# A change to a kernel

A Trainium2 kernel in raw Bass. Each change is traced through the code before it is run; then its result is given, and at the end why.

## The inputs

From the reference program:

~~~python
D_MODEL = 1024
BATCH = 1
SEQ = 256
DEPTH = 1
CHUNK = 64
N_ATTN_HEADS = 8
HEAD_DIM = 64
D_ATTN = N_ATTN_HEADS * HEAD_DIM
D_LRU = D_MODEL - D_ATTN
N_LRU_BLOCKS = 8
LRU_BLOCK = D_LRU // N_LRU_BLOCKS
CONV_WIDTH = 4
LRU_C = 8.0
N_IDX_HEADS = 8
IDX_DIM = 64
TOPK_MAX = 256
Q_BLOCK = 128
NUM_BUCKETS = 32
MAX_DISTANCE = 128
D_FF = 2816
N_MOD = 9
EPS = 1e-6
SPLIT_SIZES = (D_ATTN, D_ATTN, D_ATTN, N_IDX_HEADS * IDX_DIM, IDX_DIM, N_IDX_HEADS, D_LRU, D_LRU)
D_IN = sum(SPLIT_SIZES)
DEPTH_2 = 2
HGRN_WIDTH = D_MODEL // 4
HGRN_HEADS = HGRN_WIDTH // HEAD_DIM
HGRN_KEY_DIM = HEAD_DIM
HGRN_VAL_DIM = HEAD_DIM
HGRN_KEY_WIDTH = HGRN_HEADS * HGRN_KEY_DIM
HGRN_CHUNK = 64
ATTN_WIDTH = 3 * D_MODEL // 8
ATTN_HEADS = ATTN_WIDTH // HEAD_DIM
DILATED_PAIRS = ((128, 1), (512, 4), (2048, 16))
ATTN_BLOCK = 128
MAX_DISTANCE_2 = 2048
SSM_WIDTH = D_MODEL - HGRN_WIDTH - ATTN_WIDTH
SSM_HEADS = SSM_WIDTH // HEAD_DIM
SSM_GROUPS = 2
SSM_STATE = 128
SSM_CONV = 4
def setup_inputs(seed=0):
    out = dict(first_inputs(seed))
    for name, value in second_inputs(seed + 1).items():
        if name != "x":
            out[name + "_2"] = value
    return out
def setup_inputs(seed=0):
    import zlib
    import numpy as np
    out = dict(_drawn_inputs(seed))
    spreads = {}
    factors = {'lru_conv_b': 3.131,
     'lru_b_a': 8.0,
     'lru_b_i': 8.0,
     'hgrn_norm_w_2': 8.0,
     'q_norm_w_2': 8.0,
     'k_norm_w_2': 8.0,
     'rel_bias_2': 5.023,
     'ssm_conv_b_2': 3.081,
     'ssm_d_2': 8.0,
     'ssm_norm_w_2': 3.837,
     'ffn_norm_w_2': 8.0,
     'peer_w_query_2': 3.271,
     'peer_sub_keys_2': 3.271,
     'peer_down_2': 3.576,
     'peer_up_2': 3.219}
    for name, (base, spread) in spreads.items():
        noise = np.random.default_rng([zlib.crc32(name.encode()), seed]).standard_normal(out[name].shape)
        drawn = base * np.exp(spread * noise) if base else spread * noise
        out[name] = jnp.asarray(drawn.astype(out[name].dtype))
    for name, factor in factors.items():
        out[name] = (out[name] * factor).astype(out[name].dtype)
    return out
~~~

## The kernel

This version passes the check below. Parts that the changes do not touch are left out, as marked.

~~~python
from contextlib import ExitStack
import math
import numpy as np
import concourse.bass as bass
from concourse import mybir
AF = mybir.ActivationFunctionType
ALU = mybir.AluOpType
AX = mybir.AxisListType
F32 = mybir.dt.float32
F32R = mybir.dt.float32r
U32 = mybir.dt.uint32
T = 256
D = 1024
# ... lines 14 to 16 left out
NSPLIT = 3
# ... lines 18 to 25 left out
STAGES = ("ffn1", "mix1", "ffn2", "hyb0", "peer0", "hyb1", "peer1")
N_TILES = {"ffn": 3 * NFF, "mix": 33, "hyb": 36, "peer": 264}
FIRST = {}
for _s in STAGES:
# ... lines 30 to 51 stand in the diff
    "mix1": (("recurrence", (4, 9, 10, 12, 13, 14, 15, 16, 17, 18, 19, 20, 21, 22, 23)), ("select", tuple(range(9, 21))),
             ("rows", (17, 19, 20, 22)), ("attention", (21, 22, 23, 24, 25, 25, 25, 26, 26, 27, 27))),
    "ffn2": (("ada", tuple(range(48))), ("rows", (47, 49, 50, 52))),
    "hyb": (("levels", tuple(range(4, 16))), ("norms0", (7, 9)), ("norms1", (9, 11)), ("norms2", (11, 13)),
            ("attention", (14, 16, 17, 18, 19, 20, 21, 22, 23, 24, 25, 26)), ("decays", (11, 12, 13, 14, 15)),
            ("hgrn", (20, 21, 22)), ("gates", (23, 23, 24, 24, 24, 26, 26, 27, 27)),
            ("conv", (21, 21, 23, 23, 25, 25, 26)), ("ssm", (27, 28, 29, 30, 31))),
# ... lines 59 to 65 stand in the diff
    "mix_act": ("mix_qi", "mix_ki", "mix_xl", "wi_copy", "mix_gl", "mix_q", "mix_k", "mix_v"),
    "hyb_act": ("hyb_sigmoid", "hyb_lf", "hyb_q", "hyb_qk", "qk_square", "dt_copy", "hyb_av", "hyb_vh", "hyb_raw", "hyb_xp", "hyb_z"),
# ... lines 68 to 82 left out
def low_engine(k):
    stage = [s for s in STAGES if FIRST[s] <= k][-1]
    for end, engines in LOWS[stage if stage in LOWS else kind_of(stage)]:
# ... lines 86 to 92 stand in the diff
def flat(a):
    return a.rearrange("p c t -> p (c t)")
def by_rows(heads, per):
    even, odd = list(range(0, heads, 2)), list(range(1, heads, 2))
    return [(even[i:i + per], odd[i:i + per]) for i in range(0, len(even), per)]
def half(h):
# ... lines 99 to 111 left out
class Signals:
# ... lines 113 to 121 left out
    def tick(self, kind, *key, by=1):
        name = SEMAPHORE.get(kind, kind)
        self.now[name] = n = self.now.get(name, 0) + by
        assert self.value.setdefault((kind, key), n) == n, (kind, key)
        return self.sem(kind), by
# ... lines 127 to 131 left out
class Memory:
    def __init__(self, nc, ctx, cols, consts):
# ... lines 134 to 138 left out
        self.at, self.end = 0, COLS
        self.raw = [self.get(1024) for _ in range(NRAW)]
        self.hi = [self.get(1024) for _ in range(NSPLIT)]
        self.lo = [self.get(1024) for _ in range(NSPLIT)]
        self.x_at = self.at
        self.x = self.get3(2, D)
# ... lines 145 to 149 left out
        self.mod = self.get(72)
        self.lb, self.sp4, self.nw = self.get(12), self.get(4), self.get(4)
        self.scales = self.get3(3, 8)
        self.work_at = self.at
        self.xn_at = self.at + 64 * T
        self.hole = self.xn_at
# ... lines 156 to 161 stand in the diff
        self.n_small, self.names = {}, {}
        self.dram = None
    def tensor(self, at, n):
        self.n += 1
        return self.nc.alloc_sbuf_tensor_at(f"sb{self.n}", [128, n], F32, offset=self.base + 4 * at)[:, :]
    def get(self, n):
        if self.hole is not None and self.at < self.hole + 2 * D and self.at + n > self.hole:
            self.at = self.hole + 2 * D
        at = self.at
        self.at += -(-n // 8) * 8
        assert self.at <= self.end, (self.at, n)
# ... lines 173 to 175 left out
    def begin(self, at, end=COLS):
        self.at, self.end = at, end
# ... lines 178 to 185 left out
    def col(self, name, k=0, n=1):
        o = self.cols[name] + k
        return self.par[:, o:o + n]
# ... lines 189 to 278 left out
    hole, M.hole = M.hole, None
# ... lines 280 to 283 left out
    M.hole = hole
# ... lines 285 to 291 left out
    M.hole = None
# ... lines 293 to 300 left out
    M.hole = hole
# ... lines 302 to 305 left out
        self.nc, self.dram, self.tiles = nc, dram, tiles
        self.S = Signals(nc, ctx)
        self.M = Memory(nc, ctx, cols, consts)
        self.place = {s: PLACES[kind_of(s)](self.M, s) for s in STAGES}
        self.banks = [ctx.enter_context(nc.psum_tensor(f"bank{k}", [128, 512], F32))[:, :] for k in range(8)]
        self.bank = {}
class Lane:
    own = None
    def __init__(self, e, K):
        self.e, self.K, self.S, self.M = e, K, K.S, K.M
# ... lines 316 to 319 left out
    def wait_ge(self, kind, *key):
        if self.S.counting:
            return
        name, v = SEMAPHORE.get(kind, kind), self.S.value[kind, key]
        if self.met.get(name, 0) < v:
            self.met[name] = v
            self.e.wait_ge(self.S.sem(kind), v)
# ... lines 327 to 338 left out
    def split(self):
        self.n_split += 1
        self.hi(self.n_split - 1)
        self.low(self.n_split - 1)
    def ahead(self, n=NSPLIT):
        while n and self.n_split - self.i < NSPLIT and self.n_split < TILES:
            self.split()
            n -= 1
# ... lines 347 to 368 left out
        for _ in range(n):
# ... lines 370 to 384 left out
    def ada_tile(self):
        pass
    def after_mod(self, j):
        self.wait_ge("mod", j, 0)
        self.wait_ge("scale", j + 1, 0)
# ... lines 390 to 401 left out
            self.wait_ge("sum", self.s, t, m)
# ... lines 403 to 409 stand in the diff
        return self.K.bank["turned", self.s, name, i % n][:, 256 * (i // n):256 * (i // n) + 256]
    def column(self, name, k):
        M, l = self.M, self.name[-1]
        if name == "x":
            return M.col(("attn_norm" if kind_of(self.name) == "hyb" else "ffn_norm") + l, k)
        if name == "att":
            return M.col("attn_out_g", k)
        if name == "attention":
            return None
        return M.col("hgrn_norm" + l, 0) if name == "hgrn" else M.col("ssm_norm" + l, k - 5)
    def split_dest(self, name):
        m, M = self.m, self.M
# ... lines 422 to 450 left out
    def end(self):
        pass
class Tensor(Lane):
# ... lines 454 to 456 left out
    def take(self):
        bank, freed = self.free.pop(0)
        for event in freed:
            self.wait_ge(*event)
        return bank
    def give(self, bank, *freed):
        self.free.append((bank, freed))
# ... lines 464 to 484 left out
        M = self.M
# ... lines 486 to 492 left out
        M, k = self.M, self.taken()
# ... lines 494 to 503 left out
        bank = self.take()
        self.K.bank[name] = bank
# ... lines 506 to 509 left out
        M, banks = self.M, [self.take() for _ in range(2)]
        self.K.bank[name] = banks
# ... lines 512 to 528 left out
    def contract(self, n, freed, lead=3):
# ... lines 530 to 551 left out
        for m in range(2):
            for i in range(lead):
# ... lines 554 to 556 left out
                elif i == lead - 1:
                    x.then_inc(*self.S.tick("sum", self.s, 1, 0))
        for t in range(2):
            for m in range(2):
                self.give(banks[t][m], (freed, self.s, t, m))
    def start(self):
        M, e = self.M, self.e
        self.wait_ge("c_in")
        self.wait_ge("c_ones")
        for m in range(2):
            bank = self.take()
            self.K.bank["c", m] = bank
# ... lines 569 to 576 stand in the diff
        bank = self.take()
        self.K.bank["rows", self.s] = bank
# ... lines 579 to 581 left out
        self.give(bank, ("gate_row", self.s))
    def lines(self):
        for i, n in enumerate((8, 6)):
            l = self.m.line[i]
            yield
            bank = self.take()
# ... lines 588 to 592 left out
            self.give(bank, ("line_act", 0) if i == 0 else ("line_dve", 1))
            yield
            yield
# ... lines 596 to 601 stand in the diff
        for j in range(NFF):
            bank = self.take()
# ... lines 604 to 606 left out
            self.give(bank, ("hidden", self.s, j))
# ... lines 608 to 610 left out
        s, K, M = self.s, self.K, self.M
# ... lines 612 to 654 left out
        M, m, e = self.M, self.m, self.e
# ... lines 656 to 670 left out
        for _ in range(8):
            yield
        bank = self.take()
# ... lines 674 to 706 left out
        M, m, e, K = self.M, self.m, self.e, self.K
# ... lines 708 to 713 left out
        bank = self.take()
# ... lines 715 to 786 left out
        bank = self.take()
# ... lines 788 to 796 left out
        M, m = self.M, self.m
# ... lines 798 to 832 left out
        M, m, e = self.M, self.m, self.e
        bank = self.take()
# ... lines 835 to 862 left out
        bank = self.take()
# ... lines 864 to 881 left out
        M, m, e, s = self.M, self.m, self.e, self.s
# ... lines 883 to 917 left out
        M, m, s = self.M, self.m, self.s
# ... lines 919 to 944 left out
        M, m, e, s = self.M, self.m, self.e, self.s
# ... lines 946 to 971 left out
        bank = self.take()
# ... lines 973 to 985 left out
        M, m, s = self.M, self.m, self.s
# ... lines 987 to 1002 left out
class Scalar(Lane):
    own = "act_own"
    def hi(self, k):
        M = self.M
        self.wait_ge("w%d" % (k % NRAW), k)
        if k >= NSPLIT:
            self.wait_ge("tile", k - NSPLIT)
# ... lines 1010 to 1026 stand in the diff
        for m in halves:
            c = slice(512 * m, 512 * (m + 1))
            if s:
                self.wait_ge("x_new", s - 1, t, m)
                self.after_xn()
            else:
                self.wait_ge("x_in")
            self.e.activation(M.xn[:, t, c], M.x[:, t, c], AF.Square, scale=1.0 / 32, accum_out=ss[:, m:m + 1]).then_inc(
                *self.S.tick("square", s, "x", t, m))
# ... lines 1036 to 1047 stand in the diff
    def plain(self, name, chunks):
        s, hi = self.s, self.split_dest(name)[0]
        n = -(-len(chunks) // 2)
        for i, k in enumerate(chunks):
# ... lines 1052 to 1055 left out
            self.e.activation(rr(hi[k]), self.turned_chunk(name, i, n), AF.Copy,
                              scale=1.0 if column is None else column).then_inc(*self.S.tick("feature", s, name, k))
    def features(self):
        if self.s:
            self.ahead()
            self.fence()
# ... lines 1062 to 1076 stand in the diff
        yield
        self.wait_ge("gate_turned", self.s)
        self.e.activation(self.m.row[0:8, 0:128], self.K.bank["rows", self.s][0:8, 0:128], AF.Copy).then_inc(
# ... lines 1080 to 1083 left out
    def gated_residual(self):
        m, s = self.m, self.s
        def square(t, h):
            self.after_sum(t, h)
            self.e.activation(m.tmp[:, t, 2 + h], self.K.bank["sums", s][t][h], AF.Square, scale=1.0 / 32,
                              accum_out=self.M.tiny(self.name, f"y_ss{t}", 2)[:, h:h + 1]).then_inc(
# ... lines 1090 to 1106 left out
    def vectors(self):
        M, e = self.M, self.e
        l1, l2, l3 = (M.tiny("ffn1", "lam%d" % i, 4) for i in (1, 2, 3))
        e.activation(l1, M.col("lru_lambda", 0, 4), AF.Abs).then_inc(*self.mark())
        self.settle()
        e.activation(l2, l1, AF.Exp, scale=-1.0).then_inc(*self.mark())
        self.settle()
        e.activation(l3, l2, AF.Ln, bias=1.0).then_inc(*self.S.tick("softplus"))
        yield
        for i in range(2):
            x = M.tiny("ffn1", "low%d" % i, 2)
            self.wait_ge("lower", i)
            e.activation(x, x, AF.Exp).then_inc(*self.S.tick("lower_exp", i))
        yield
        yield
    def lines(self):
# ... lines 1123 to 1125 left out
        self.e.activation(l.line[0:8, :], self.K.bank["line", 0][0:8, 0:384], AF.Copy).then_inc(*self.S.tick("line_act", 0))
# ... lines 1127 to 1131 left out
    def hidden(self, j):
# ... lines 1133 to 1136 left out
        self.e.activation(m.sg[j % 3], self.K.bank["hidden", s, j][:, 0:256], AF.Silu).then_inc(*self.S.tick("silu", s, j))
        self.wait_ge("hidden", s, j)
# ... lines 1139 to 1149 stand in the diff
        self.tasks = {"rows": self.rows()}
        if self.s == 0:
# ... lines 1152 to 1161 left out
    def attention(self, heads):
        m, s, M, K = self.m, self.s, self.M, self.K
        groups, parts = score_groups(heads), turn_parts(heads)
        def exps(g):
            t, lists = groups[g]
            mx, sums = M.tiny(self.name, f"mx{t}", heads), M.tiny(self.name, f"sums{t}", heads)
            for h in sorted(lists[0] + lists[1]):
                p = m.p[h, t]
                self.wait_ge("biased", s, h, t)
                self.e.activation(p, p, AF.Exp, scale=-1.0, bias=mx[:, h:h + 1], accum_out=sums[:, h:h + 1]).then_inc(
                    *self.S.tick("exp", s, h, t))
        def copy(j):
# ... lines 1174 to 1177 left out
            self.e.activation(m.pt[j % 3][:, 0:w], K.bank["turn", s, j][:, 0:w], AF.Copy).then_inc(*self.S.tick("pt", s, j))
        return exps, copy
    def recurrence(self):
        M, m, e = self.M, self.m, self.e
# ... lines 1182 to 1184 left out
        for c in range(4):
            bank = self.K.bank["lru_gate", c]
            self.wait_ge("lru_gate", c)
            e.activation(m.rg[:, c], bank[:, 0:256], AF.Sigmoid, bias=M.col("lru_b_a", c)).then_inc(*self.mark())
            e.activation(m.ig[:, c], bank[:, 256:512], AF.Sigmoid, bias=M.col("lru_b_i", c)).then_inc(*self.S.tick("lru_i", c))
# ... lines 1190 to 1194 left out
        for c in range(4):
            e.activation(m.th[:, c], m.rg[:, c], AF.Tanh, scale=v8[:, c:c + 1]).then_inc(*self.S.tick("lru_tanh", c))
        yield
        e.preload_act_table_set("natural_log_exp_and_others")
        for c in range(4):
            e.activation(m.aa[:, c], m.rg[:, c], AF.Exp, scale=m8[:, c:c + 1]).then_inc(*self.S.tick("lru_a", c))
# ... lines 1201 to 1207 left out
        e.activation(m.th, m.th, AF.Exp, scale=0.5).then_inc(*self.S.tick("lru_mult"))
# ... lines 1209 to 1218 left out
        e.activation(rs, self.K.bank["lru_norm"][:, 0:256], AF.Ln, scale=1.0 / 512, bias=M.const("eps")).then_inc(
            *self.S.tick("lru_ln"))
        self.wait_ge("lru_ln")
        e.activation(rs, rs, AF.Exp, scale=-0.5).then_inc(*self.S.tick("lru_rs"))
        yield
        for c in range(4):
            self.wait_ge("lru_scaled", c)
            e.activation(rr(m.rec_hi[:, c]), m.xc[:, c], AF.Copy).then_inc(*self.S.tick("lru_hi", c))
        yield
    def mix_attention(self):
        m, s = self.m, self.s
        exps, copy = self.attention(8)
        def square(t):
            self.wait_ge("attended", s, t)
            self.e.activation(m.bm[t].rearrange("p h s -> p (h s)")[:, 0:512], m.at[:, t], AF.Square,
                              accum_out=self.M.tiny("mix1", f"att_ss{t}")).then_inc(*self.S.tick("square", s, "att", t))
# ... lines 1235 to 1254 left out
    def recurrent(self, i):
        M, m, e, bank = self.M, self.m, self.e, self.K.bank["xl", i]
# ... lines 1257 to 1259 left out
        for c in range(2 * i, 2 * i + 2):
            x = e.activation(m.xc[:, c], bank[:, 256 * (c % 2):256 * (c % 2) + 256], AF.Identity,
                             scale=M.col("lru_conv_w", 12 + c), bias=M.col("lru_conv_b", c))
        x.then_inc(*self.S.tick("mix_xl", i))
    def mix(self):
        M, m, e, K, dram = self.M, self.m, self.e, self.K, self.K.dram
# ... lines 1266 to 1275 left out
        bank = K.bank["ki",]
# ... lines 1277 to 1293 left out
        for i in range(4):
            dst = (m.qT, m.kT)[i // 2]
            self.two(dst[:, 2 * (i % 2):2 * (i % 2) + 2], ("mix_q", i) if i < 2 else ("mix_k", i), ("qk", i),
                     scale=0.125 if i < 2 else 1.0)
# ... lines 1298 to 1337 left out
        self.e.activation(rs, rs, AF.Exp, scale=-0.5).then_inc(*self.S.tick("norm_rs", s, i))
# ... lines 1339 to 1362 left out
        M, m, e, s = self.M, self.m, self.e, self.s
# ... lines 1364 to 1368 left out
        e.activation(e1, e1, AF.Exp, scale=-1.0).then_inc(*self.mark())
# ... lines 1370 to 1400 left out
        M, m, s, e = self.M, self.m, self.s, self.e
# ... lines 1402 to 1416 left out
    def hyb(self, l):
        M, m, e, K, s, dram = self.M, self.m, self.e, self.K, self.s, self.K.dram
# ... lines 1419 to 1452 left out
        for i in SSM_PAIRS:
# ... lines 1454 to 1458 left out
            for c in range(i, i + n):
                x = e.activation(m.ax[:, c], bank[:, 256 * (c - i):256 * (c - i + 1)], AF.Identity,
                                 scale=M.col(f"ssm_conv_w{l}", 21 + c), bias=M.col(f"ssm_conv_b{l}", c))
# ... lines 1462 to 1464 left out
        for t in range(2):
            e.activation(m.sz[:, t, 128:384], K.bank["z", s][t][:, 0:256], AF.Silu).then_inc(*self.S.tick("hyb_z", s, t))
# ... lines 1467 to 1475 left out
    def search(self):
        m, s = self.m, self.s
        for t in range(2):
# ... lines 1479 to 1486 left out
            self.e.activation(m.keep[:, :, 128 * t:128 * (t + 1)],
                              self.K.bank["found", s, t][:, 0:384].rearrange("p (j t) -> p j t", j=3), AF.Copy).then_inc(
                *self.S.tick("kept", s, t))
            yield
    def gates(self):
        m, s = self.m, self.s
        def store(g):
# ... lines 1494 to 1497 left out
            self.e.activation(c[:, k:], bank[:, k:], AF.Copy).then_inc(*self.S.tick("gates_copy", s, g))
# ... lines 1499 to 1527 left out
    def up(self, n):
# ... lines 1529 to 1535 left out
        self.e.activation(rr(flat(m.his[peer_ring(n)])), flat(m.C[:, 4 * n:4 * n + 4]), AF.Copy).then_inc(
            *self.S.tick("up_hi", s, n))
    def peer(self, l):
        M, m, e, K, s, dram = self.M, self.m, self.e, self.K, self.s, self.K.dram
        self.features()
        e.dma_start(dram["save"], M.x).then_inc(*self.S.tick("x_saved", s, by=16))
        e.dma_start(m.sk, dram["sub_keys"][l]).then_inc(*self.S.tick("sk_in", s, by=16))
# ... lines 1543 to 1555 left out
        def part(j):
            if j == 4:
                self.after_tile(136 + 3)
                self.wait_ge("x_saved", s)
                e.dma_start(M.x, dram["save"]).then_inc(*self.S.tick("x_back", s, by=16))
# ... lines 1561 to 1565 left out
class Vector(Lane):
    own = "dve_own"
    def low(self, k):
        M = self.M
        if LOW[k] == "dve":
            self.wait_ge("hi", k)
            self.e.tensor_tensor(rr(M.lo[k % NSPLIT]), M.raw[k % NRAW], M.hi[k % NSPLIT], ALU.subtract).then_inc(
                *self.S.tick("lo_dve", k))
    def start(self):
        self.e.memset(self.M.c_ones[0:1, :], 1.0).then_inc(*self.S.tick("c_ones"))
# ... lines 1576 to 1582 stand in the diff
            self.wait_ge("silu_c", m)
        self.wait_ge("ada%d" % ada_slot(n), n)
        self.e.tensor_tensor_reduce(w, w, M.sc, 1.0, 0.0, ALU.mult, ALU.add, M.mod[:, o:o + 1]).then_inc(
            *self.S.tick("ada_dve", n))
        if n >= ADA_FIRST and o % 8 == 7:
            self.wait_ge("ada_dve", n)
            self.modulation(o // 8, 0, 8)
# ... lines 1590 to 1596 stand in the diff
            self.e.scalar_tensor_tensor(M.scales[:, i, k:k + n], m, 1.0, M.col(name, k, n), ALU.add, ALU.mult).then_inc(
                *self.S.tick("scale", j, k))
# ... lines 1599 to 1606 left out
        M = self.M
# ... lines 1608 to 1616 left out
    def shifted(self):
        M, s, f = self.M, self.s, self.m.f
# ... lines 1619 to 1622 left out
        for k in range(8):
# ... lines 1624 to 1630 left out
            if s and k == 4:
                self.split()
# ... lines 1633 to 1649 stand in the diff
        n = -(-len(chunks) // 2)
        for i, k in enumerate(chunks):
# ... lines 1652 to 1658 left out
    def features(self):
        if kind_of(self.name) in ("hyb", "peer"):
            self.ahead()
            self.plain("x", list(range(8)))
        else:
            self.shifted()
    def rows(self):
        M, j = self.M, SHIFT[self.name] + 2
        name, factor = POST[self.name]
        self.wait_ge("mod", j, 0)
# ... lines 1669 to 1674 left out
    def gated_residual(self):
        M, m, s, e = self.M, self.m, self.s, self.e
        def times(t, h):
            self.wait_ge("square", s, "y", t, h)
            self.wait_ge("row_in", s)
            e.tensor_tensor(m.tmp[:, t, h], self.K.bank["sums", s][t][h], m.row[:, 512 * h:512 * (h + 1)], ALU.mult).then_inc(
# ... lines 1681 to 1703 left out
    def residual(self):
        M, s = self.M, self.s
        def add(t, h):
# ... lines 1707 to 1710 left out
            self.e.tensor_tensor(x, self.K.bank["sums", s][t][h], x, ALU.add).then_inc(*self.S.tick("x_new", s, t, h))
# ... lines 1712 to 1723 left out
    def vectors(self):
        M, e = self.M, self.e
        for l in range(2):
            e.tensor_scalar(M.nw[:, 2 * l:2 * l + 1], M.col(f"q_norm{l}"), 0.125, None, op0=ALU.mult)
            e.tensor_scalar(M.nw[:, 2 * l + 1:2 * l + 2], M.col(f"k_norm{l}"), 1.0, None, op0=ALU.mult).then_inc(*self.mark())
        self.nw_done = self.n_own
        l3, l4 = M.tiny("ffn1", "lam3", 4), M.tiny("ffn1", "lam4", 4)
        e.tensor_scalar(l4, M.col("lru_lambda", 0, 4), -1.0, 0.0, op0=ALU.mult, op1=ALU.max).then_inc(*self.mark())
        yield
        self.wait_ge("softplus")
# ... lines 1734 to 1736 left out
        e.tensor_scalar(M.sp4, l4, 4.0, None, op0=ALU.mult).then_inc(*self.mark())
# ... lines 1738 to 1745 left out
        for i in range(2):
            self.wait_ge("lower_exp", i)
# ... lines 1748 to 1763 left out
        for _ in range(4):
# ... lines 1765 to 1772 left out
    def hidden(self, j):
# ... lines 1774 to 1780 left out
        self.wait_ge("hidden_hi", s, j)
# ... lines 1782 to 1793 stand in the diff
        if self.s == 0:
# ... lines 1795 to 1804 left out
    def attention(self, heads, bias):
        m, s, M, K, e = self.m, self.s, self.M, self.K, self.e
# ... lines 1807 to 1815 left out
        def attended(t, out):
            inv = M.tiny(self.name, f"inv{t}", heads)
            self.wait_ge("exp", s, heads - 1, t)
            e.reciprocal(inv, M.tiny(self.name, f"sums{t}", heads)).then_inc(*self.mark())
# ... lines 1820 to 1827 left out
        M, m, e = self.M, self.m, self.e
# ... lines 1829 to 1851 left out
    def recurrence(self):
        M, m, e = self.M, self.m, self.e
        v8, m8 = M.tiny("mix1", "v8", 4), M.tiny("mix1", "m8", 4)
        self.settle(self.sp4_done)
        e.tensor_scalar(v8, M.sp4, 2.0, None, op0=ALU.mult)
# ... lines 1857 to 1898 left out
        for c in range(4):
            e.scalar_tensor_tensor(m.xc[:, c], m.rg[:, c], M.col("lru_out_g", c), m.th[:, 0], ALU.mult, ALU.mult).then_inc(
# ... lines 1901 to 1906 left out
        M, m, s, e = self.M, self.m, self.s, self.e
# ... lines 1908 to 1923 left out
        for _ in range(3):
# ... lines 1925 to 1933 left out
        M, m, e, K = self.M, self.m, self.e, self.K
# ... lines 1935 to 1962 left out
        M, m, e, s, K = self.M, self.m, self.e, self.s, self.K
# ... lines 1964 to 2025 left out
        M, m, s, l = self.M, self.m, self.s, int(self.name[-1])
# ... lines 2027 to 2058 left out
        M, m, e, s, l = self.M, self.m, self.e, self.s, self.name[-1]
# ... lines 2060 to 2088 left out
        M, m, e, s = self.M, self.m, self.e, self.s
# ... lines 2090 to 2102 left out
        M, m, e, s, l = self.M, self.m, self.e, self.s, self.name[-1]
# ... lines 2104 to 2114 left out
        M, m, e, s, K = self.M, self.m, self.e, self.s, self.K
# ... lines 2116 to 2152 left out
        M, m, s = self.M, self.m, self.s
# ... lines 2154 to 2173 left out
    def best_of_keys(self, t, h):
        m, e, s, g = self.m, self.e, self.s, h // 2
        bank = self.K.bank["keys", s, t, g]
# ... lines 2177 to 2184 left out
        first = self.n_own - 1
# ... lines 2186 to 2197 left out
    def search(self):
        M, m, e, s = self.M, self.m, self.e, self.s
        iota16 = M.const("iota")[:, 0:16]
        e8, r8 = M.tiny(self.name, "e8", 8), M.tiny(self.name, "r8", 8)
        for t in range(2):
# ... lines 2203 to 2215 left out
            for h0 in range(0, 8, 2):
# ... lines 2217 to 2222 left out
                first = self.n_own - 1
# ... lines 2224 to 2279 left out
        M, m, e, s = self.M, self.m, self.e, self.s
# ... lines 2281 to 2346 left out
class Gpsimd(Lane):
    own = "pool_own"
    def low(self, k):
        M = self.M
        if LOW[k] == "pool":
            self.wait_ge("hi", k)
            self.e.tensor_tensor(rr(M.lo[k % NSPLIT]), M.raw[k % NRAW], M.hi[k % NSPLIT], ALU.subtract).then_inc(
                *self.S.tick("lo_pool", k))
    def start(self):
        M, e, dram = self.M, self.e, self.K.dram
# ... lines 2357 to 2371 stand in the diff
        self.e.tensor_tensor(r, v, half if n == 1 else half.to_broadcast([128, n]), ALU.pow).then_inc(*self.S.tick("rstd", *key))
    def root(self, s, t):
        self.rstd(self.norm_of(s, f"x_r{t}"), self.norm_of(s, f"x_v{t}"), 1, s, "x", t)
    def features(self):
# ... lines 2376 to 2389 stand in the diff
            self.rstd(M.tiny(self.name, f"y_r{t}"), M.tiny(self.name, f"y_v{t}"), 1, s, "y", t)
# ... lines 2391 to 2402 left out
    def lines(self):
        e, dram = self.e, self.K.dram
        for i, (n, table, onehot) in enumerate(((8, "rel_bias", "buckets1"), (6, "rel_bias_2", "buckets2"))):
            l = self.m.line[i]
            scratch = dram[f"scratch{i + 1}"]
            e.dma_start(l.oh[0:32, :], dram[onehot]).then_inc(*self.S.tick("onehot_in", i, by=16))
            e.dma_start(l.tab[0:32, 0:n], dram[table]).then_inc(*self.S.tick("table_in", i, by=16))
            if i:
                e.dma_start(l.ex[0:n, :], dram["counts2"]).then_inc(*self.S.tick("extra_in", by=16))
            yield
            yield
            self.wait_ge(*(("line_act", 0) if i == 0 else ("line_dve", 1)))
            e.dma_start(scratch[0], l.line[0:n, :]).then_inc(*self.S.tick("line_out", i, by=16))
            self.wait_ge("line_out", i)
            same = bass.AP(scratch.tensor, 0, [[0, 128], [384, n], [1, 384]])
            e.dma_start(scratch[1:129], same).then_inc(*self.S.tick("scratch", i, by=16))
# ... lines 2419 to 2426 stand in the diff
                self.root(0, t)
# ... lines 2428 to 2434 left out
        for _ in range(10):
# ... lines 2436 to 2444 left out
        M = self.M
# ... lines 2446 to 2473 left out
        M = self.M
# ... lines 2475 to 2485 left out
        M, m, s = self.M, self.m, self.s
# ... lines 2487 to 2520 left out
class Sync(Lane):
    def load(self, k):
        self.e.dma_start(self.M.raw[k % NRAW], self.K.tiles[k]).then_inc(*self.S.tick("w%d" % (k % NRAW), k, by=16))
    def low(self, k):
        if k + NRAW < TILES:
# ... lines 2526 to 2546 stand in the diff
            self.load(k)
# ... lines 2548 to 2554 stand in the diff
        yield
        yield
        self.wait_ge("gate_row", s)
        self.e.dma_start(line, m.row[0:8, 0:128]).then_inc(*self.S.tick("row_out", s, by=16))
        yield
        self.wait_ge("row_out", s)
        self.e.dma_start(m.row, bass.AP(line.tensor, line.offset, [[0, 128], [1, D]])).then_inc(
            *self.S.tick("row_in", s, by=16))
        yield
    def ffn(self):
        self.ahead()
        self.tasks = {"ada": self.ada_tiles(self.name), "rows": self.rows()}
# ... lines 2567 to 2583 left out
    def end(self):
        out = self.K.dram["out"].rearrange("b (t p) d -> p (b t) d", p=128)
        for t, c, m in ((0, slice(0, 1024), 1), (1, slice(0, 512), 0), (1, slice(512, 1024), 1)):
            self.wait_ge("x_new", self.s, t, m)
            self.e.dma_start(out[:, t, c], self.M.x[:, t, c]).then_inc(*self.S.tick("out", t, m, by=16))
# ... lines 2589 to 2592 left out
        K = Kernel(nc, ctx, dram, tiles, cols, consts)
        for name, engine in ENGINES:
# ... lines 2595 to 2632 left out
def columns_T(w):
    n = w.shape[1] // 128
    return np.ascontiguousarray(w.reshape(8, 128, n, 128).transpose(2, 1, 0, 3)).reshape(n, 128, 1024)
# ... lines 2636 to 2652 left out
def constants():
# ... lines 2654 to 2677 left out
    first = where["reset64"][0]
    both = np.concatenate(parts, axis=1)
# ... lines 2680 to 2695 left out
    one["counts2"] = np.ascontiguousarray(np.broadcast_to(ln, (6, 384)))
    return one, where
def prepare(inputs):
# ... lines 2699 to 2706 stand in the diff
        out[f + "_down"] = a[f + "_w_down"][0].reshape(NFF, 128, 1024)
    w = a["w_in"][0]
    q, k, v, qi, ki, wi, xl, gl = np.split(w, [512, 1024, 1536, 2048, 2112, 2120, 2632], axis=1)
    idx = padded(np.concatenate([ki, wi], axis=1), 128)
    out["mix1_in"] = np.concatenate([columns_T(np.concatenate([qi, idx, xl, gl, q, k], axis=1)), columns_N(v)])
# ... lines 2712 to 2717 left out
    out["lru_gates"] = gates.reshape(128, 1024)
# ... lines 2719 to 2764 left out
def kernel(**inputs):
# ... lines 2766 to 2769 left out
    dram, feed = {}, {}
    for name, a in arrays.items():
        feed[f"in_{name}_dram"] = a
        dram[name] = nc.dram_tensor(f"in_{name}_dram", a.shape, mybir.dt.from_np(a.dtype), kind="ExternalInput").ap()
    for name, n in (("scratch1", 8), ("scratch2", 6)):
        dram[name] = nc.dram_tensor(name, (129, n, 384), F32, kind="Internal").ap()
    dram["line"] = nc.dram_tensor("line", (3, 8, 128), F32, kind="Internal").ap()
    dram["save"] = nc.dram_tensor("save", (128, 2, D), F32, kind="Internal").ap()
    dram["out"] = nc.dram_tensor("out_0_dram", (1, T, D), F32, kind="ExternalOutput").ap()
# ... lines 2779 to 2782 left out
~~~

## The check

Each version is built for the chip and then run in the instruction-level simulator with its race detector on. The run must end, and the outputs must be finite and agree with the reference within bounds. A version can fail by a data race, a semaphore race, a deadlock, NaN or inf, wrong values, a read of memory that it has not written, or a refusal by the build. The simulator fills memory that was never written with NaN and refuses most reads of bytes that still belong to an earlier tile.

## Change 1, to the kernel above

~~~diff
--- before.py
+++ after.py
@@ -30,22 +30,22 @@
     FIRST[_s] = sum(N_TILES[s.rstrip("012")] for s in STAGES[:len(FIRST)])
 TILES = sum(N_TILES[s.rstrip("012")] for s in STAGES)
 LOWS = {
-    "ffn1": ((1, ("dve",)), (3, ("pool",)), (63, ("dve", "dve", "dve", "dve", "dve", "pool")), (66, ("dve",))),
+    "ffn1": ((3, ("dve",)), (63, ("dve", "dve", "dve", "dve", "dve", "pool")), (66, ("dve",))),
     "mix1": ((33, ("dve",)),),
     "ffn2": ((3, ("dve",)), (63, ("dve", "dve", "dve", "dve", "dve", "pool")), (66, ("dve",))),
     "hyb": ((1, ("dve",)), (3, ("pool",)), (36, ("dve",))),
     "peer": ((1, ("dve",)), (3, ("pool",)), (11, ("dve", "pool")), (73, ("pool", "pool", "pool", "dve")), (137, ("dve",)),
              (261, ("dve", "pool")), (264, ("dve",))),
 }
-ADA_ORDER = [8 * j + k for k in range(8) for j in (1, 0)] + list(range(16, 72))
+ADA_ORDER = [8 * j + k + i for k in range(0, 8, 2) for j in (0, 1) for i in range(2)] + list(range(16, 72))
 ADA_AT = {o: n for n, o in enumerate(ADA_ORDER)}
 ADA_FIRST = 16
-ADA_HALF = 10
 ADA_SLOTS = (10, 4)
+ADA_LATE = 64
 SHIFT = {"ffn1": 0, "mix1": 3, "ffn2": 6}
 POST = {"ffn1": ("ffn1_post_g", 0.5), "mix1": ("mix_post_g", 1.0), "ffn2": ("ffn2_post_g", 0.5)}
 PRE_G = {1: ("ffn1_pre_g", 0), 4: ("mix_pre_g", 1), 7: ("ffn2_pre_g", 2)}
-ADA_BESIDE = (1, 4, 6, 11)
+ADA_TENSOR = (0, 1, 4, 5, 8, 9, 12, 13)
 ADA_COUNT = {"ffn1": (48, 62), "ffn2": (8, 48)}
 BESIDE = {
     "ffn1": (("vectors", (0, 1, 2)), ("bias", (0, 6, 7, 8, 14, 15)), ("ada", tuple(range(62))), ("rows", (13, 15, 16, 18))),
@@ -59,7 +59,7 @@
     "peer": (("search", tuple(range(8, 68))), ("gates", tuple(range(70, 134)))),
 }
 TOGETHER = {
-    "setup_act": ("silu_c", "ada_act", "softplus", "lower_exp", "line_act"),
+    "setup_act": ("silu_c", "silu_cols", "softplus", "lower_exp", "line_act"),
     "lru_pe": ("lru_gate", "lru_norm"),
     "lru_act": ("lru_i", "lru_tanh", "lru_a", "lru_a2", "lru_mult", "lru_square", "lru_ln", "lru_rs", "lru_hi"),
     "lru_dve": ("lru_conv", "lru_scales", "lru_m2", "lru_bb", "lru_out", "lru_scaled", "lru_lo"),
@@ -86,7 +86,9 @@
         if k - FIRST[stage] < end:
             return engines[k % len(engines)]
 def ada_slot(n):
-    return n % ADA_SLOTS[0] if n < ADA_FIRST else (n - ADA_FIRST) % ADA_SLOTS[1]
+    if n < ADA_FIRST:
+        return n
+    return (n - ADA_FIRST) % ADA_SLOTS[0] if n < ADA_LATE else (n - ADA_LATE) % ADA_SLOTS[1]
 LOW = [low_engine(k) for k in range(TILES)]
 def rr(ap):
     return ap.bitcast(F32R)
@@ -156,6 +158,8 @@
         self.xn = self.tensor(self.xn_at, 2 * D).rearrange("p (t d) -> p t d", t=2)
         self.sc = self.tensor(COLS - 1024, 1024)
         self.ada = [self.tensor(COLS - 1024 * (k + 2), 1024) for k in range(ADA_SLOTS[0])]
+        self.ada += [self.tensor(self.work_at + o, 1024) for o in (9216, 10240, 14848, 18432, 19456, 22528)]
+        self.c_cols, self.sc_cols = self.tensor(self.work_at + D + 128, 8), self.tensor(self.work_at + D + 136, 8)
         self.c_row = self.tensor(self.work_at, D)
         self.c_ones = self.tensor(self.work_at + D, 128)
         self.con_hyb = None
@@ -403,7 +407,7 @@
     def after_tile(self, k):
         self.wait_ge("tile", FIRST[self.name] + k)
     def after_ada(self, n):
-        self.wait_ge("ada_act" if n in ADA_BESIDE else "ada_dve", n)
+        self.wait_ge("ada_pe" if n in ADA_TENSOR else "ada_dve", n)
     def norm_of(self, s, name, n=1):
         return self.M.tiny(STAGES[s - 1] if s else "start", name, n)
     def turned_chunk(self, name, i, n):
@@ -569,8 +573,22 @@
             e.matmul(bank, M.c_ones[0:1, :], M.c_row[0:1, 512 * m:512 * (m + 1)], start=True, stop=True).then_inc(
                 *self.S.tick("c_wide", m))
             self.give(bank, ("silu_c", m))
+        self.ada_columns(0)
+        self.ada_columns(4)
         self.wait_ge("par_in")
         self.wait_ge("con_in")
+    def ada_columns(self, first):
+        M, e, bank = self.M, self.e, self.take()
+        self.wait_ge("silu_cols")
+        self.K.bank["ada", ADA_ORDER[first]] = bank
+        for i in range(2):
+            n = first + i
+            w = M.ada[ada_slot(n)]
+            self.wait_ge("ada%d" % ada_slot(n), n)
+            for c in range(8):
+                x = e.matmul(bank[:, i:i + 1], w[:, 128 * c:128 * (c + 1)], M.sc_cols[:, c:c + 1], start=(c == 0), stop=(c == 7))
+            x.then_inc(*self.S.tick("ada_pe", n))
+        self.give(bank, ("mod", 0, ADA_ORDER[first]))
     def rows(self):
         M = self.M
         yield
@@ -596,6 +614,9 @@
     def ffn(self):
         m = self.m
         self.features()
+        if self.s == 0:
+            self.ada_columns(8)
+            self.ada_columns(12)
         self.tasks = {"rows": self.rows()}
         if self.s == 0:
             self.tasks["bias"] = self.lines()
@@ -1010,17 +1031,11 @@
         self.e.activation(rr(M.hi[k % NSPLIT]), M.raw[k % NRAW], AF.Copy).then_inc(*self.S.tick("hi", k))
     def start(self):
         M = self.M
+        self.wait_ge("c_cols")
+        self.e.activation(M.sc_cols, M.c_cols, AF.Silu).then_inc(*self.S.tick("silu_cols"))
         for m in range(2):
             self.wait_ge("c_wide", m)
             self.e.activation(M.sc[:, 512 * m:512 * (m + 1)], self.K.bank["c", m], AF.Silu).then_inc(*self.S.tick("silu_c", m))
-    def ada_tile(self):
-        M, n = self.M, self.n_ada
-        self.n_ada += 1
-        if n in ADA_BESIDE:
-            o = ADA_ORDER[n]
-            w = M.ada[ada_slot(n)]
-            self.wait_ge("ada_mul", n)
-            self.e.activation(w, w, AF.Copy, accum_out=M.mod[:, o:o + 1]).then_inc(*self.S.tick("ada_act", n))
     def squares(self, s, t, halves=(0, 1)):
         M = self.M
         ss = self.norm_of(s, f"x_ss{t}", 2)
@@ -1036,12 +1051,12 @@
     def shifted(self, k):
         M, s = self.M, self.s
         j = SHIFT[self.name]
-        half = 4 * (k // 4) if s == 0 else 0
+        first = 2 * (k // 2) if s == 0 else 0
         self.wait_ge("turned", s, "x", k % 4)
         if k >= 4:
             self.wait_ge("h_lo", s, "x", k - 4)
-        self.wait_ge("mod", j, half)
-        self.wait_ge("scale", j + 1, half)
+        self.wait_ge("mod", j, first)
+        self.wait_ge("scale", j + 1, first)
         self.e.activation(self.m.f[k % 4], self.turned_chunk("x", k, 4), AF.Identity,
                           scale=M.scales[:, PRE_G[j + 1][1], k:k + 1], bias=M.mod[:, 8 * j + k:8 * j + k + 1]).then_inc(
             *self.S.tick("feature", s, "x", k))
@@ -1062,15 +1077,11 @@
         for k in range(8):
             if kind_of(self.name) in ("hyb", "peer"):
                 break
-            if self.s == 0 and k % 4 == 0:
-                while self.n_ada < (ADA_FIRST if k else ADA_HALF):
-                    if self.n_ada == ADA_FIRST - 1:
-                        self.split()
-                    self.ada_tile()
-            if self.s == 0 and k in (4, 6):
-                self.ahead(1 if k == 4 else NSPLIT)
+            if self.s == 0 and k == 6:
+                self.split()
             self.shifted(k)
         else:
+            self.ahead()
             return
         self.plain("x", list(range(8)))
     def rows(self):
@@ -1139,11 +1150,8 @@
         self.e.activation(rr(m.hid_hi[:, j]), m.hd[j % 3], AF.Copy).then_inc(*self.S.tick("hidden_hi", s, j))
     def ffn(self):
         if self.s == 0:
-            for i in range(6):
-                if i == 4:
-                    self.squares(0, 0)
-                    self.squares(0, 1)
-                self.ada_tile()
+            self.squares(0, 0)
+            self.squares(0, 1)
             self.wait_ge("par_in")
             self.wait_ge("con_in")
         self.features()
@@ -1576,7 +1584,7 @@
     def ada_tile(self):
         M, n = self.M, self.n_ada
         self.n_ada += 1
-        if n in ADA_BESIDE:
+        if n in ADA_TENSOR:
             return
         o, w = ADA_ORDER[n], M.ada[ada_slot(n)]
         for m in range(2):
@@ -1590,7 +1598,8 @@
     def modulation(self, j, k, n):
         M = self.M
         m = M.mod[:, 8 * j + k:8 * j + k + n]
-        self.e.tensor_tensor(m, m, M.col("b_ada", 8 * j + k, n), ALU.add).then_inc(*self.S.tick("mod", j, k))
+        sums = self.K.bank["ada", k][:, 0:n] if j == 0 else m
+        self.e.tensor_tensor(m, sums, M.col("b_ada", 8 * j + k, n), ALU.add).then_inc(*self.S.tick("mod", j, k))
         if j in PRE_G:
             name, i = PRE_G[j]
             self.wait_ge("mod", j, k)
@@ -1633,17 +1642,15 @@
         rest(7)
         self.ahead()
     def beginning(self, k):
-        if k % 4 == 0:
-            while self.n_ada < (ADA_FIRST if k else ADA_HALF):
-                if self.n_ada == ADA_FIRST - 1:
-                    self.split()
+        if k == 6:
+            self.split()
+        if k % 2 == 0:
+            while self.n_ada < 2 * k + 4:
                 self.ada_tile()
             for j in range(2):
-                for i in range(4):
+                for i in range(2):
                     self.after_ada(ADA_AT[8 * j + k + i])
-                self.modulation(j, k, 4)
-        if k in (4, 6):
-            self.ahead(1 if k == 4 else NSPLIT)
+                self.modulation(j, k, 2)
     def plain(self, name, chunks):
         s = self.s
         hi, lo = self.split_dest(name)
@@ -1782,12 +1789,15 @@
         self.e.tensor_tensor(rr(m.hid_lo[:, j]), h, m.hid_hi[:, j], ALU.subtract).then_inc(*self.S.tick("hidden_lo", s, j))
     def ffn(self):
         if self.s == 0:
-            for _ in range(6):
+            for _ in range(4):
                 self.ada_tile()
             self.wait_ge("par_in")
             self.wait_ge("con_in")
             for t in range(2):
                 self.root(0, t)
+            for _ in range(4):
+                self.ada_tile()
+            for t in range(2):
                 self.normalise(0, t)
         self.features()
         self.tasks = {"rows": self.rows(), "ada": self.ada_tiles(self.name)}
@@ -2357,15 +2367,6 @@
         e.dma_start(M.x, dram["x"].rearrange("b (t p) d -> p b t d", p=128)[:, 0]).then_inc(*self.S.tick("x_in", by=16))
         e.dma_start(M.con, dram["consts"]).then_inc(*self.S.tick("con_in", by=16))
         e.dma_start(M.par, dram["params"]).then_inc(*self.S.tick("par_in", by=16))
-    def ada_tile(self):
-        M, n = self.M, self.n_ada
-        self.n_ada += 1
-        if n in ADA_BESIDE:
-            w = M.ada[ada_slot(n)]
-            for m in range(2):
-                self.wait_ge("silu_c", m)
-            self.wait_ge("ada%d" % ada_slot(n), n)
-            self.e.tensor_tensor(w, w, M.sc, ALU.mult).then_inc(*self.S.tick("ada_mul", n))
     def rstd(self, r, v, n, *key):
         half = self.M.const("minus_half")
         self.wait_ge("mean", *key)
@@ -2376,14 +2377,6 @@
         if self.s:
             self.ahead()
             self.fence()
-            return
-        for k in (0, 4, 6):
-            while self.n_ada < (ADA_FIRST if k else ADA_HALF):
-                if self.n_ada == ADA_FIRST - 1:
-                    self.split()
-                self.ada_tile()
-            if k:
-                self.ahead(1 if k == 4 else NSPLIT)
     def gated_residual(self):
         M, s = self.M, self.s
         def root(t):
@@ -2419,8 +2412,6 @@
             yield
     def ffn(self):
         if self.s == 0:
-            for _ in range(6):
-                self.ada_tile()
             self.wait_ge("par_in")
             self.wait_ge("con_in")
             for t in range(2):
@@ -2526,21 +2517,28 @@
             self.after_low(k)
             self.load(k + NRAW)
     def ada_load(self, n):
+        if n >= ADA_LATE + ADA_SLOTS[1]:
+            self.after_ada(n - ADA_SLOTS[1])
+        elif n >= ADA_LATE:
+            self.after_ada(n - 8)
+        elif n >= ADA_FIRST + ADA_SLOTS[0]:
+            self.after_ada(n - ADA_SLOTS[0])
+        elif n >= ADA_FIRST:
+            self.after_ada(n - ADA_FIRST)
         i = ada_slot(n)
-        if n >= ADA_SLOTS[0]:
-            self.after_ada(n - ADA_SLOTS[0] if n < ADA_FIRST else n - ADA_SLOTS[1] if n >= ADA_FIRST + ADA_SLOTS[1]
-                           else ADA_SLOTS[0] + n - ADA_FIRST)
         self.e.dma_start(self.M.ada[i], self.K.dram["w_ada"][ADA_ORDER[n]]).then_inc(*self.S.tick("ada%d" % i, n, by=16))
     def ada_tile(self):
         self.n_ada += 1
-        if self.n_ada + 2 < len(ADA_ORDER):
-            self.ada_load(self.n_ada + 2)
+        n = self.n_ada
+        end = min(n + min(3 + (n - ADA_FIRST) // 4, 8), ADA_LATE + ADA_SLOTS[1]) if n <= ADA_LATE else min(n + 3, len(ADA_ORDER))
+        while self.n_loaded < end:
+            self.ada_load(self.n_loaded)
+            self.n_loaded += 1
     def start(self):
+        self.e.dma_start(self.M.c_cols, self.K.dram["c_cols"]).then_inc(*self.S.tick("c_cols", by=16))
         self.e.dma_start(self.M.c_row[0:1, :], self.K.dram["c"]).then_inc(*self.S.tick("c_in", by=16))
-        for n in range(ADA_SLOTS[0]):
-            self.ada_load(n)
-        for n in range(ADA_SLOTS[0], ADA_FIRST):
-            if n == ADA_FIRST - 1:
+        for n in range(ADA_FIRST):
+            if n == 12:
                 self.load(0)
             self.ada_load(n)
         for k in range(1, NRAW):
@@ -2548,7 +2546,7 @@
         self.split()
         for n in range(ADA_FIRST, ADA_FIRST + 3):
             self.ada_load(n)
-        self.n_ada = ADA_FIRST
+        self.n_ada, self.n_loaded = ADA_FIRST, ADA_FIRST + 3
     def rows(self):
         m, s = self.m, self.s
         line = self.K.dram["line"][SHIFT[self.name] // 3]
@@ -2699,8 +2697,10 @@
     a = {k: np.asarray(v) for k, v in inputs.items()}
     out, consts = constants()
     out["x"] = a["x"]
-    out["w_ada"] = np.ascontiguousarray(a["w_ada"][0].T).reshape(72, 128, 1024)
+    ada = np.ascontiguousarray(a["w_ada"][0].T).reshape(72, 128, 1024)
+    out["w_ada"] = np.concatenate([columns_T(a["w_ada"][0][:, :1024]), ada[8:]])
     out["c"] = a["c"]
+    out["c_cols"] = np.ascontiguousarray(a["c"].reshape(8, 128).T)
     for f in ("ffn1", "ffn2"):
         out[f + "_gate"] = columns_T(a[f + "_w_gate"][0])
         out[f + "_up"] = columns_T(a[f + "_w_up"][0])
~~~

### Trace

1. Hunks in order.
 - LOWS ffn1: tiles 0–2 go to "dve". ADA_ORDER is regrouped in pairs, ADA_LATE = 64 is new, and ADA_TENSOR replaces ADA_BESIDE.
 - TOGETHER: "silu_cols" replaces "ada_act" in setup_act.
 - ada_slot: tiles below 16 have sixteen slots, tiles 16–63 use 10, later ones 4.
 - Memory: six slots at work offsets 9216, 10240, 14848, 18432, 19456, 22528; c_cols at 1152, sc_cols at 1160.
 - after_ada: "ada_pe" or "ada_dve".
 - Tensor: ada_columns, called for 0 and 4 in start, 8 and 12 after features.
 - Scalar: Silu on columns; the ada work is removed; shifted waits per pair; splits move.
 - Vector: modulation reads PSUM for j = 0, beginning goes by pairs, ffn is reordered.
 - Gpsimd: ada work and its early splits are removed.
 - Sync: new reuse waits, prefetch depth, c_cols DMA.
 - prepare: w_ada tiles 0–7 in column layout, plus c_cols.

2. Order and values. ADA_ORDER begins 0,1,8,9,2,3,10,11,4,5,12,13,6,7,14,15. Positions (0,1,4,5,8,9,12,13) hold 0..7, exactly the tiles that `columns_T(a["w_ada"][0][:, :1024])` re-lays. Tile n holds w[128c+p, 128n+col] at partition p, column 128c+col. `c.reshape(8, 128).T` holds c[128c+p] at (p,c). The matmul computes lhsT.T @ rhs, so eight accumulations over c give the required product with silu(c). The concatenation has 8 + 64 = 72 tiles. Values agree.

3. PSUM groups. Does `start=(c == 0)` for column i=1 destroy column 0? The Trainium skill says that `first_mm` clears written-bits of the bank, not data, and column 0's group has already ended. Column 0 survives. Operands are fp32 from SBUF, output is fp32 in PSUM, one column wide: legal.

4. Bank names and frees. first = 0,4,8,12 gives names ("ada", 0,2,4,6), matching `self.K.bank["ada", k]` for k = 0,2,4,6. The free event `("mod", 0, ADA_ORDER[first])` is ticked by `modulation(j, k, 2)` with the same k. DVE waits both ada_pe tiles through `after_ada(ADA_AT[8 * j + k + i])` before reading `[:, 0:2]`. One DVE input is PSUM, the other is b_ada in SBUF. The reader and the next writer of the bank are ordered.

5. Can bank rotation lock? If the eight start in numeric order, start uses 0,1 for c, then 2,3 for ada. turned_chunk(…, 4) names four turned banks, which would be 4–7. ada_columns(8) and (12) then get 0 and 1, freed by silu_c. A later taker of 2 waits for mod(0,0), which needs only tiles 0–3. No cycle appears; the body of Tensor.features is left out.

6. DVE loops. ffn consumes n=0..3 (2,3 run), root, then 4..7 (6,7 run). beginning(0): limit 4, already 8; it waits tiles 0,1,2,3. beginning(2): limit 8; tiles 4–7. beginning(4): limit 12, runs 10,11. beginning(6): limit 16, runs 14,15. Scale waits `mod` itself. M.mod for j=1 is read after ada_dve. Scalar's `first = 2 * (k // 2)` matches the keys 0,2,4,6.

7. Split order. Scalar does hi(0) before shifted(6), after shifted(5), which needs mod(0,4) and h_lo 1. DVE's low(0) in beginning(6) waits hi(0); modulation for 4 precedes it. Is there a circle through Sync? Its start issues all sixteen ada loads before `self.split()`, whose after_low(0) needs only those loads and w0. No circle. The added `ahead()` in the for-else is a no-op for later stages, because n_split − i is already 3.

8. Gpsimd. Tiles 0–2 are no longer pool's, so the first ffn1 low on it is tile 5. ahead() splits while n_split − i is below 3, at most three times a call, so dropped early splits can be made up; the calling step lines are left out. "ada_mul" has no remaining waiter in the printed lines. Its lines() DMAs may now start earlier; their addresses are left out.

9. Slot reuse. n=16..25 uses slots 0..9 and waits after_ada(0..9). n=26 uses slot 0, waits 16; n=63 uses slot 7, waits 53. n=64 uses slot 0, whose last user is 56 (40 % 10 = 0): waits 56. n=67, slot 3, waits 59. n=68 waits 64. Each wait names the right previous holder and the right semaphore, so wait values on ada0..ada15 are not crossed either.

10. Prefetch. Start loads to 18. First ada_tile: n=17, end 20. n=36: end 44; loading 43 waits tile 33. n=60: end 68. n=65: end min(68,72), nothing new. n=66: end 69, waits tile 64. n=69: end 72, the last. All 72 are loaded, and the depth of eight stays below ten slots.

11. New slots over the work region. xn occupies 16384–18432; the slot at 14848 ends at 15872 and the next starts at 18432, so xn is untouched. c_ones ends at 1152; c_cols 1152–1160, sc_cols 1160–1168 are disjoint from it. Is anything in ffn1's work written before these are read? Tiles 10,11,14,15 are consumed by DVE, 12,13 and sc_cols by PE before its hidden loop. Chunks of hidden written after PE's hidden matmuls would be ordered behind those reads; an h or f chunk placed there could race. The ffn layout is left out, so no overlap can be shown.

12. Slots 4–9 now live through ffn1, and tile 67 is held in slot 3 past it. Old code had four slots for tiles 16 onward, so slot 3 belonged to that set. Whether another buffer shares 4–9 in ffn1 is left out. Semaphores grow by about seven (ada10–15, c_cols, ada_pe, less ada_mul); the total cannot be formed.

13. setup_act order on Scalar: silu_cols is value 1, silu_c 2 and 3, then the others. Scalar issues silu_cols first and needs only c_cols, the first Sync DMA. PE waits silu_cols after its c matmuls. This is consistent.

14. Weighing. Every printed dependency closes. The riskiest access is PE's late read of sc_cols and tiles 12,13 inside ffn1's work region; chunk 6 itself is held back by `self.wait_ge("mod", j, first)`, while earlier chunks rest on the unseen layout. The forecast is a pass, with a data race as the main alternative.

Verdict before the run: it passes the check (chance of passing: 66 in 100).

### Result

The version passed the check. It also gave the right result on a Trainium2 chip.

## Why change 1 passed

A near version failed with a data race:

~~~text
PsumBankConflict: PSUM bank conflict (core 0): DVE READ(bank2) and the earlier PE WRITE(bank2) both use PSUM bank 2, partitions 0-31, and nothing orders them: the earlier instruction is PE instruction #34 and engine DVE is only synchronized with PE instructions through #18.
Prior Instruction I-11269 :  PE Matmult out=[dt.float32@bank2_set+3:[[512, 128], [1, 1]]] in=[dt.float32@sb42_90_set+7:[[8, 128], [1, 1]], dt.float32@sb30_78_set+896:[[1024, 128], [1, 128]]] start_tensor_calc=False stop_tensor_calc=True tile_size=(128, 128) tile_position=(0, 0)  update:S[ada_pe]++1
[cut]
~~~

From that version to this one:

~~~diff
--- before.py
+++ after.py
@@ -574,18 +574,20 @@
                 *self.S.tick("c_wide", m))
             self.give(bank, ("silu_c", m))
-        self.K.bank["ada"] = self.take()
-        self.ada_columns(0, 4)
+        self.ada_columns(0)
+        self.ada_columns(4)
         self.wait_ge("par_in")
         self.wait_ge("con_in")
-    def ada_columns(self, *pairs):
-        M, e = self.M, self.e
+    def ada_columns(self, first):
+        M, e, bank = self.M, self.e, self.take()
         self.wait_ge("silu_cols")
-        for n in [n + i for n in pairs for i in range(2)]:
-            o, w = ADA_ORDER[n], M.ada[ada_slot(n)]
+        self.K.bank["ada", ADA_ORDER[first]] = bank
+        for i in range(2):
+            n = first + i
+            w = M.ada[ada_slot(n)]
             self.wait_ge("ada%d" % ada_slot(n), n)
             for c in range(8):
-                x = e.matmul(self.K.bank["ada"][:, o:o + 1], w[:, 128 * c:128 * (c + 1)], M.sc_cols[:, c:c + 1],
-                             start=(c == 0), stop=(c == 7))
+                x = e.matmul(bank[:, i:i + 1], w[:, 128 * c:128 * (c + 1)], M.sc_cols[:, c:c + 1], start=(c == 0), stop=(c == 7))
             x.then_inc(*self.S.tick("ada_pe", n))
+        self.give(bank, ("mod", 0, ADA_ORDER[first]))
     def rows(self):
         M = self.M
@@ -614,6 +616,6 @@
         self.features()
         if self.s == 0:
-            self.ada_columns(8, 12)
-            self.give(self.K.bank["ada"], ("mod", 0, 6))
+            self.ada_columns(8)
+            self.ada_columns(12)
         self.tasks = {"rows": self.rows()}
         if self.s == 0:
@@ -1597,5 +1599,5 @@
         M = self.M
         m = M.mod[:, 8 * j + k:8 * j + k + n]
-        sums = self.K.bank["ada"][:, k:k + n] if j == 0 else m
+        sums = self.K.bank["ada", k][:, 0:n] if j == 0 else m
         self.e.tensor_tensor(m, sums, M.col("b_ada", 8 * j + k, n), ALU.add).then_inc(*self.S.tick("mod", j, k))
         if j in PRE_G:
~~~

The place where this could most easily break is PSUM. DVE reads finished ada columns with `sums = self.K.bank["ada", k][:, 0:n] if j == 0 else m` while PE still produces later ones. `ada_columns` opens with `M, e, bank = self.M, self.e, self.take()`, so each pair of columns gets a bank of its own, and `self.give(bank, ("mod", 0, ADA_ORDER[first]))` lets it be reused only after DVE's modulation has read it. Before that read, `self.after_ada(ADA_AT[8 * j + k + i])` waits for both of the pair's `ada_pe` ticks.

The near version put all eight columns in one `self.K.bank["ada"]`. DVE waited only for the pair it was about to read, while PE could already be writing another column of the same bank. The message shows this: a DVE read and a PE write, both on bank 2, partitions 0-31, with DVE synchronized with PE only through #18 and the write being #34. The write lands at `bank2_set+3`, column 3, which belongs to the second pair, so the read is likely modulation(0, 0) of columns 0 and 1.

The deciding rule is the Trainium skill's PSUM page and the message alike: two engines on one bank and quadrant must be ordered, even at disjoint columns.

The trace in hindsight. Step 4 decided it: the four bank names, the two `after_ada` waits and the free event. It says "The reader and the next writer of the bank are ordered" but does not state that sharing one bank across pairs would collide; step 3 treats a bank only for written-bits. Step 14 calls PE's late read of sc_cols and tiles 12,13 the riskiest access; the near run points to the PSUM bank instead.

Step 9 holds: every slot and wait in it recounts correctly. Three details elsewhere are wrong, and none changes a conclusion. Step 5 says that mod(0,0) needs only tiles 0–3, but DVE runs tiles 6 and 7 before it in its own order. Step 7 says that after_low(0) needs only the ada loads and w0, but DVE reaches low(0) only after its waits for par_in and con_in and its earlier chunks. Step 8 says that tiles 0–2 are no longer pool's, but the old table gave pool only tiles 1 and 2.

Steps 5, 8, 11 and 12 rest on left-out lines; the pass settles their doubts for the simulator, and the chip gave the right result.

To carry over. When an engine begins reading finished columns of a PSUM bank while TensorE still writes others, check that the pieces lie in different banks (or quadrants), or that the read waits for the last write to that bank, or that the writes still to come wait for the read; disjoint columns are not enough.
